# A change to a kernel

A Trainium2 kernel in Tile. Each change is traced through the code before it is run; then its result is given, and at the end why.

## The reference

~~~python
import jax, jax.numpy as jnp
from jax import lax
import numpy as np
D_MODEL = 1024
BATCH = 1
SEQ = 1024
DEPTH = 1
CHUNK = 128
GM_GROUPS = 8
GM_WIDTH = 512
GM_GROUP_DIM = GM_WIDTH // GM_GROUPS
N_HEADS = 8
N_KV_HEADS = 2
HEAD_DIM = 64
Q_PER_KV = N_HEADS // N_KV_HEADS
Q_WIDTH = N_HEADS * HEAD_DIM
KV_WIDTH = N_KV_HEADS * HEAD_DIM
WINDOW = 128
BLOCK = 128
N_BRANCH = 2
D_FF = ((-(-8 * D_MODEL // 3) + 255) // 256) * 256
IN_WIDTH = 2 * GM_WIDTH + Q_WIDTH + 2 * KV_WIDTH + N_BRANCH * D_MODEL
N_MOD = 6
EPS = 1e-6
NEG_INF = -1e30
kernel_name = "hybrid_gmlp_swa_alibi_adaln_encoder"
def rmsnorm(x, gain):
    xf = x.astype(jnp.float32)
    y = xf * lax.rsqrt(jnp.mean(xf * xf, axis=-1, keepdims=True) + EPS)
    return (y * gain.astype(jnp.float32)).astype(x.dtype)
def alibi_slopes():
    h = jnp.arange(1, N_HEADS + 1, dtype=jnp.float32)
    return jnp.exp2(-8.0 * h / N_HEADS)
def gmlp_branch(u, v, v_gain, w_s, b_s):
    b, s, _ = u.shape
    u = jax.nn.gelu(u)
    v = rmsnorm(jax.nn.gelu(v), v_gain)
    v = v.reshape(b, s // CHUNK, CHUNK, GM_GROUPS, GM_GROUP_DIM)
    mixed = jnp.einsum('gts,bnsgc->bntgc', w_s, v) + b_s.T[None, None, :, :, None]
    return u * mixed.reshape(b, s, GM_WIDTH)
def window_attention_branch(q, k, v, q_gain, k_gain, sink):
    b, s, _ = q.shape
    nb = s // BLOCK
    q = rmsnorm(q.reshape(b, s, N_HEADS, HEAD_DIM), q_gain)
    k = rmsnorm(k.reshape(b, s, N_KV_HEADS, HEAD_DIM), k_gain)
    v = v.reshape(b, s, N_KV_HEADS, HEAD_DIM)
    qb = q.reshape(b, nb, BLOCK, N_KV_HEADS, Q_PER_KV, HEAD_DIM)
    def band(t):
        tp = jnp.pad(t, ((0, 0), (BLOCK, BLOCK), (0, 0), (0, 0)))
        tp = tp.reshape(b, nb + 2, BLOCK, N_KV_HEADS, HEAD_DIM)
        return jnp.concatenate([tp[:, :-2], tp[:, 1:-1], tp[:, 2:]], axis=2)
    kb, vb = band(k), band(v)
    logits = jnp.einsum('bnqkgd,bnskd->bnkgqs', qb, kb).astype(jnp.float32) * (HEAD_DIM ** -0.5)
    qi = jnp.arange(BLOCK)[:, None]
    kj = jnp.arange(3 * BLOCK)[None, :]
    dist = jnp.abs(kj - BLOCK - qi)
    kpos = jnp.arange(nb)[:, None] * BLOCK - BLOCK + jnp.arange(3 * BLOCK)[None, :]
    valid = (dist <= WINDOW)[None] & ((kpos >= 0) & (kpos < s))[:, None, :]
    slopes = alibi_slopes().reshape(N_KV_HEADS, Q_PER_KV)
    bias = -slopes[:, :, None, None] * dist.astype(jnp.float32)[None, None]
    logits = jnp.where(valid[None, :, None, None], logits + bias[None, None], NEG_INF)
    sink_logit = jnp.broadcast_to(
        sink.astype(jnp.float32).reshape(1, 1, N_KV_HEADS, Q_PER_KV, 1, 1),
        logits.shape[:-1] + (1,))
    probs = jax.nn.softmax(jnp.concatenate([logits, sink_logit], axis=-1), axis=-1)[..., :-1]
    out = jnp.einsum('bnkgqs,bnskd->bnqkgd', probs.astype(vb.dtype), vb)
    return out.reshape(b, s, Q_WIDTH)
def hybrid_layer(x, c, w_ada, b_ada, norm1_g, w_in, gm_v_g, gm_w_s, gm_b_s,
                 q_norm_g, k_norm_g, attn_sink, w_a, w_b, w_o, norm2_g,
                 w_ffn_in, w_ffn_out):
    mod = jax.nn.silu(c) @ w_ada + b_ada
    sh1, sc1, gt1, sh2, sc2, gt2 = jnp.split(mod[:, None, :], N_MOD, axis=-1)
    h = rmsnorm(x, norm1_g) * (1.0 + sc1) + sh1
    z = h @ w_in
    cuts = np.cumsum([GM_WIDTH, GM_WIDTH, Q_WIDTH, KV_WIDTH, KV_WIDTH, D_MODEL]).tolist()
    u, v, q, k, va, gate_a, gate_b = jnp.split(z, cuts, axis=-1)
    a_out = gmlp_branch(u, v, gm_v_g, gm_w_s, gm_b_s) @ w_a
    b_out = window_attention_branch(q, k, va, q_norm_g, k_norm_g, attn_sink) @ w_b
    merged = jax.nn.sigmoid(gate_a) * a_out + jax.nn.sigmoid(gate_b) * b_out
    x = x + gt1 * (merged @ w_o)
    h2 = rmsnorm(x, norm2_g) * (1.0 + sc2) + sh2
    f_gate, f_up = jnp.split(h2 @ w_ffn_in, 2, axis=-1)
    x = x + gt2 * ((jax.nn.silu(f_gate) * f_up) @ w_ffn_out)
    return x
def setup_inputs(seed: int = 0) -> dict:
    key = jax.random.key(seed)
    ks = jax.random.split(key, 20)
    f32 = jnp.float32
    def nrm(k, shape, scale):
        return jax.random.normal(k, shape, f32) * scale
    def gain(k, shape):
        return 1.0 + 0.02 * jax.random.normal(k, shape, f32)
    L, D = DEPTH, D_MODEL
    return {
        "x": nrm(ks[0], (BATCH, SEQ, D), 1.0),
        "c": nrm(ks[1], (BATCH, D), 1.0),
        "w_ada": nrm(ks[2], (L, D, N_MOD * D), 0.5 * D ** -0.5),
        "b_ada": nrm(ks[3], (L, N_MOD * D), 0.02),
        "norm1_g": gain(ks[4], (L, D)),
        "w_in": nrm(ks[5], (L, D, IN_WIDTH), D ** -0.5),
        "gm_v_g": gain(ks[6], (L, GM_WIDTH)),
        "gm_w_s": nrm(ks[7], (L, GM_GROUPS, CHUNK, CHUNK), CHUNK ** -0.5),
        "gm_b_s": gain(ks[8], (L, GM_GROUPS, CHUNK)),
        "q_norm_g": gain(ks[9], (L, HEAD_DIM)),
        "k_norm_g": gain(ks[10], (L, HEAD_DIM)),
        "attn_sink": nrm(ks[11], (L, N_HEADS), 0.5),
        "w_a": nrm(ks[12], (L, GM_WIDTH, D), GM_WIDTH ** -0.5),
        "w_b": nrm(ks[13], (L, Q_WIDTH, D), Q_WIDTH ** -0.5),
        "w_o": nrm(ks[14], (L, D, D), D ** -0.5),
        "norm2_g": gain(ks[15], (L, D)),
        "w_ffn_in": nrm(ks[16], (L, D, 2 * D_FF), D ** -0.5),
        "w_ffn_out": nrm(ks[17], (L, D_FF, D), D_FF ** -0.5),
    }
def reference(x, c, w_ada, b_ada, norm1_g, w_in, gm_v_g, gm_w_s, gm_b_s,
              q_norm_g, k_norm_g, attn_sink, w_a, w_b, w_o, norm2_g,
              w_ffn_in, w_ffn_out):
    for l in range(DEPTH):
        x = hybrid_layer(x, c, w_ada[l], b_ada[l], norm1_g[l], w_in[l], gm_v_g[l],
                         gm_w_s[l], gm_b_s[l], q_norm_g[l], k_norm_g[l], attn_sink[l],
                         w_a[l], w_b[l], w_o[l], norm2_g[l], w_ffn_in[l], w_ffn_out[l])
    return x
_drawn_inputs = setup_inputs
def setup_inputs(seed=0):
    import zlib
    import numpy as np
    out = dict(_drawn_inputs(seed))
    spreads = {}
    factors = {'b_ada': 2.792,
     'norm1_g': 8.0,
     'gm_v_g': 8.0,
     'gm_b_s': 8.0,
     'q_norm_g': 8.0,
     'k_norm_g': 8.0,
     'attn_sink': 8.0,
     'norm2_g': 8.0}
    for name, (base, spread) in spreads.items():
        noise = np.random.default_rng([zlib.crc32(name.encode()), seed]).standard_normal(out[name].shape)
        drawn = base * np.exp(spread * noise) if base else spread * noise
        out[name] = __import__('jax').numpy.asarray(drawn.astype(out[name].dtype))
    for name, factor in factors.items():
        out[name] = (out[name] * factor).astype(out[name].dtype)
    return out
~~~

## The kernel

This version passes the check below. Parts that the changes do not touch are left out, as marked.

~~~python
from contextlib import ExitStack
import concourse.bass as bass
import concourse.tile as tile
from concourse import mybir
from concourse.masks import make_identity
from concourse._compat import with_exitstack
F32 = mybir.dt.float32
F32R = mybir.dt.float32r
BF16 = mybir.dt.bfloat16
AF = mybir.ActivationFunctionType
ALU = mybir.AluOpType
AX = mybir.AxisListType
PSUM = bass.MemoryType.PSUM
P = 128
D = 1024
S = 1024
KT = D // P
HALF = 512
NT = HALF // P
NB = S // P
GW = 512
GROUPS = 8
HD = 64
NH = 8
NKV = 2
QPK = NH // NKV
DFF = 2816
NF = DFF // P
EPS = 1e-6
NEG = -1e30
UNIT = 1024
@with_exitstack
def kernel_body(
# ... lines 34 to 60 stand in the diff
    outT: bass.AP,
):
    nc = tc.nc
    V, A, G, T = nc.vector, nc.scalar, nc.gpsimd, nc.tensor
    pool = lambda name, bufs=1, **kw: tc.tile_pool(name=name, bufs=bufs, **kw)
    const = ctx.enter_context(pool("const"))
# ... lines 67 to 73 stand in the diff
    n_names = [0]
    def nm(s):
        n_names[0] += 1
        return f"{s}_{n_names[0]}"
    def mm_bank():
        return psum.tile([P, 512], F32, tag="mm", name=nm("mm"))
    def at_bank():
# ... lines 81 to 86 stand in the diff
        )
    def hid():
        return hpool.tile([P, 2048], F32R, tag="h", name=nm("h")).rearrange(
            "p (a b) -> p a b", a=4
# ... lines 91 to 99 stand in the diff
        h = wpool.tile([P, UNIT], F32R, tag="wh", name=nm("wh"))
        l = wpool.tile([P, UNIT], F32R, tag="wl", name=nm("wl"))
        A.copy(h, r)
        (eng or V).tensor_tensor(l, r, h.bitcast(F32), op=ALU.subtract)
        return h, l
    def mm3(out, a, b, first, last):
        T.matmul(out, a[0], b[0], start=first, stop=False)
        T.matmul(out, a[0], b[1], start=False, stop=False)
        T.matmul(out, a[1], b[0], start=False, stop=last)
    def mm3t(out, a, b, first, last):
        T.matmul(out, a[0], b[0], start=first, stop=False)
        T.matmul(out, a[0], b[1], start=False, stop=False)
        T.matmul(out, a[1], b[0], start=False, stop=last)
    ident = const.tile([P, P], F32, tag="ident", name="ident")
    make_identity(nc, ident)
    identr = const.tile([P, P], F32R, tag="identr", name="identr")
# ... lines 116 to 139 stand in the diff
        )
        o = mod[:, col : col + 1]
        if gain is None:
            V.tensor_tensor(o, acc_mod[:, col : col + 1], bada[:, col : col + 1], op=ALU.add)
        else:
            V.scalar_tensor_tensor(
# ... lines 146 to 170 stand in the diff
               allow_small_or_imprecise_dtypes=True)
        V.tensor_scalar(d1[:, :384], d0[:, :384], -1.0, None, op0=ALU.mult)
        V.tensor_tensor(d0[:, :384], d0[:, :384], d1[:, :384], op=ALU.max)
        V.tensor_scalar(d1[:, :384], d0[:, :384], float(P), NEG, op0=ALU.is_gt, op1=ALU.mult)
        for h in range(NH):
            V.scalar_tensor_tensor(
                out=bias[:, h, :], in0=d0[:, :384], scalar=-(2.0 ** -(h + 1)),
# ... lines 178 to 193 stand in the diff
            ident.unsqueeze(1).to_broadcast([P, n, P]),
            r[:, :n].unsqueeze(2).to_broadcast([P, n, P]),
            op=ALU.mult,
# ... lines 197 to 205 stand in the diff
        else:
            q = tmp()
# ... lines 208 to 218 stand in the diff
        (eng or V).tensor_tensor(dl, src, dh.bitcast(F32), op=ALU.subtract)
    def kv_post(i, ps, vts):
        kk = small.tile([P, P], F32, tag="kk", name=nm("kk"), bufs=2)
        A.activation(kk, ps[:, :P], AF.Square)
        ms = sm(2, "kms")
        V.tensor_reduce(out=ms, in_=kk.rearrange("p (h d) -> p h d", d=HD), axis=AX.X, op=ALU.add)
# ... lines 225 to 231 stand in the diff
                in1=gqk, op0=ALU.mult, op1=ALU.mult,
            )
        V.tensor_copy(kd[:, :, 1, :], kd[:, :, 0, :])
        vt = attp.tile([P, 2, P], F32R, tag="vt", name=nm("vt"), bufs=5)
        split(ps[:, P : 2 * P], vt[:, 0, :], vt[:, 1, :])
        vts[i] = vt
        pt = at_bank()
        for h in range(NKV):
            T.transpose(pt[:, h * P : (h + 1) * P], kd[:, h].rearrange("p a b -> p (a b)"), ident)
        src = pt[:, : NKV * P].rearrange("p (h t) -> p h t", t=P)
        cols = slice(i * P, (i + 1) * P)
        A.copy(kbuf[:, 0, :, cols], src)
        V.tensor_tensor(kbuf[:, 1, :, cols], src, kbuf[:, 0, :, cols].bitcast(F32), op=ALU.subtract)
    def q_post(ps, qdst):
        qq = tmp()
        A.activation(qq, ps, AF.Square)
        ms = sm(NH, "qms")
        V.tensor_reduce(out=ms, in_=qq.rearrange("p (h d) -> p h d", d=HD), axis=AX.X, op=ALU.add)
        V.tensor_scalar(ms, ms, 1.0 / HD, EPS, op0=ALU.mult, op1=ALU.add)
        r = sm(NH, "qrs")
        G.tensor_tensor(r, ms, nhalf[:, :NH], op=ALU.pow)
        V.tensor_tensor(
            qq.rearrange("p (h d) -> p h d", d=HD), ps.rearrange("p (h d) -> p h d", d=HD),
# ... lines 255 to 328 stand in the diff
        + [(SH2 + i, None) for i in range(8)]
        + [(GT2 + i, None) for i in range(8)]
    )
    def ada_next(n):
# ... lines 333 to 409 stand in the diff
        oH = midt(F32R, 4)
# ... lines 411 to 447 stand in the diff
            for e in range(2):
                g = 2 * gp + e
                wc = slice(g * P, (g + 1) * P)
                pe = pg[:, e * 256 : (e + 1) * 256]
                mm3(pe, (ws[0][:, wc], ws[1][:, wc]), (vH[:, g, :], vL[:, g, :]), True, True)
                uu = ut[:, :, g * HD : (g + 1) * HD]
# ... lines 454 to 457 left out
        for ct in range(4):
            pt = at_bank()
            for t in range(NT):
                T.transpose(pt[:, t * P : (t + 1) * P], ut[:, t, ct * P : (ct + 1) * P], ident)
            split(pt, gH[:, ct, :], gL[:, ct, :])
        mH = [None, None]
        mL = [None, None]
        for d in range(KT):
            if d % 4 == 0:
# ... lines 467 to 512 stand in the diff
                mm3(pw, (wo[0][:, kc], wo[1][:, kc]),
                    (mH[k // 4][:, k % 4, :], mL[k // 4][:, k % 4, :]), k == 0, k == KT - 1)
            x1 = xr if hf == 0 else x1B[d // 4][:, d % 4, :]
            V.scalar_tensor_tensor(out=x1, in0=pw, scalar=mod[:, GT1 + d : GT1 + d + 1], in1=xr,
# ... lines 517 to 538 stand in the diff
        wg = unit(w_gate[f])
        wu = unit(w_up[f])
        for hf in range(2):
            pss = []
            for w in (wg, wu):
                pg = mm_bank()
                for k in range(KT):
                    kc = slice(k * P, (k + 1) * P)
# ... lines 547 to 551 left out
            cols = slice(hf * HALF, (hf + 1) * HALF)
            split(sg, gH[:, sl, cols], gL[:, sl, cols])
    def ffn_out(f0, gH, gL, last):
        ws = [unit(w_out[f0 + e]) for e in range(2)]
        for d in range(KT):
            dc = slice(d * P, (d + 1) * P)
            pos = [at_bank() for _ in range(2)]
            for e in range(2):
# ... lines 560 to 564 left out
                for hf in range(2):
                    cols = slice(hf * HALF, (hf + 1) * HALF)
                    T.matmul(pos[hf], wl[:, dc], gH[:, e, cols], start=False, stop=e == 1)
            for hf in range(2):
                x1 = x1s[hf][d // 4][:, d % 4, :]
                V.scalar_tensor_tensor(out=x1, in0=pos[hf], scalar=mod[:, GT2 + d : GT2 + d + 1],
                                       in1=x1, op0=ALU.mult, op1=ALU.add)
                if last:
                    nc.sync.dma_start(
                        outT[d * P : (d + 1) * P, hf * HALF : (hf + 1) * HALF], x1)
    pend = None
    for f0 in range(0, NF, 2):
        gH = fp.tile([P, 2, S], F32R, tag="gH", name=nm("gH"))
# ... lines 578 to 583 stand in the diff
    ffn_out(*pend, True)
def _layout(inputs):
    import numpy as np
    def ft(w):
        k, n = w.shape
        return w.reshape(k // 128, 128, n // 128, 128).transpose(2, 1, 0, 3).reshape(n // 128, 128, k)
# ... lines 590 to 597 stand in the diff
    x = a["x"][0]
    xt = x.T
# ... lines 600 to 628 stand in the diff
    }
    return {k: np.ascontiguousarray(v) for k, v in out.items()}
def kernel(**inputs):
    import numpy as _np
    import concourse.bacc as _bacc
# ... lines 634 to 638 left out
    for name, a in _layout(inputs).items():
        arrays[f"in_{name}_dram"] = a
        args.append(nc.dram_tensor(f"in_{name}_dram", a.shape, _mybir.dt.from_np(a.dtype), kind="ExternalInput").ap())
    args.append(nc.dram_tensor("out_0_dram", (1024, 1024), _mybir.dt.float32, kind="ExternalOutput").ap())
# ... lines 643 to 647 left out
~~~

## The check

Each version is built for the chip and then run in the instruction-level simulator with its race detector on. The run must end, and the outputs must be finite and agree with the reference within bounds. A version can fail by a data race, a semaphore race, a deadlock, NaN or inf, wrong values, a read of memory that it has not written, or a refusal by the build. The simulator fills memory that was never written with NaN and refuses most reads of bytes that still belong to an earlier tile. Tile gives a tile its slot at its first write; tiles of one tag take their slots in the order in which the code first writes them, while other ready work may be reordered; a deadlock over slots is found when the kernel is built.

## Change 1, to the kernel above

~~~diff
--- before.py
+++ after.py
@@ -34,27 +34,20 @@
     ctx: ExitStack,
     tc: tile.TileContext,
     xT: bass.AP,
-    xTh: bass.AP,
     c: bass.AP,
-    w_ada: bass.AP,
-    b_ada: bass.AP,
-    g1: bass.AP,
+    cols: bass.AP,
+    rowv: bass.AP,
+    w_ada1: bass.AP,
+    w_ada2: bass.AP,
     w_u: bass.AP,
     w_v: bass.AP,
     w_q: bass.AP,
     w_kv: bass.AP,
     w_ga: bass.AP,
     w_gb: bass.AP,
-    v_gain: bass.AP,
     w_s: bass.AP,
-    b_s: bass.AP,
-    q_gain: bass.AP,
-    k_gain: bass.AP,
-    sink: bass.AP,
-    w_a: bass.AP,
-    w_b: bass.AP,
+    w_ab: bass.AP,
     w_o: bass.AP,
-    g2: bass.AP,
     w_gate: bass.AP,
     w_up: bass.AP,
     w_out: bass.AP,
@@ -67,7 +60,7 @@
     wpool = ctx.enter_context(pool("wpool", 3))
     hpool = ctx.enter_context(pool("hpool", 4))
     mid = ctx.enter_context(pool("mid", 8))
-    t2 = ctx.enter_context(pool("t2", 5))
+    t2 = ctx.enter_context(pool("t2", 4))
     small = ctx.enter_context(pool("small", 4))
     dram = ctx.enter_context(tc.tile_pool(name="dram", bufs=1, space=bass.MemoryType.DRAM))
     psum = ctx.enter_context(pool("psum", 4, space=PSUM))
@@ -81,6 +74,8 @@
         return psum.tile([P, 512], F32, tag="at", name=nm("at"))
     def tmp(dt=F32):
         return t2.tile([P, 512], dt, tag="t2", name=nm("t2"))
+    def stream(tag):
+        return t2.tile([P, 512], F32, tag=tag, name=nm(tag), bufs=2)
     def midt(dt, shape):
         return mid.tile([P, 2048], dt, tag="mid", name=nm("mid")).rearrange(
             "p (a b) -> p a b", a=shape
@@ -91,9 +86,13 @@
         )
     def sm(n, name):
         return small.tile([P, n], F32, tag=name, name=nm(name))
+    def load(dst, src):
+        tc.keep_in_program_order(nc.sync.dma_start(dst, src))
+    def store(dst, src):
+        nc.gpsimd.dma_start(dst, src)
     def raw_unit(src):
         r = wpool.tile([P, UNIT], F32, tag="raw", name=nm("raw"))
-        nc.sync.dma_start(r, src)
+        load(r, src)
         return r
     def unit(src, eng=None):
         r = raw_unit(src)
@@ -116,24 +115,27 @@
     V.tensor_copy(identr, ident)
     ones = const.tile([P, P], F32, tag="ones", name="ones")
     V.memset(ones, 1.0)
+    zeros = const.tile([P, P], F32R, tag="zeros", name="zeros")
+    V.tensor_scalar(zeros, ones, 0.0, None, op0=ALU.mult)
     nhalf = const.tile([P, 16], F32, tag="nhalf", name="nhalf")
     V.memset(nhalf, -0.5)
+    cc = const.tile([P, 72], F32, tag="cc", name="cc")
+    bada, g1c, g2c, bsT = cc[:, :48], cc[:, 48:56], cc[:, 56:64], cc[:, 64:72]
+    badap = const.tile([P, 48], F32, tag="badap", name="badap")
     silu_c = const.tile([P, D], F32, tag="silu_c", name="silu_c")
-    nc.scalar.dma_start(silu_c, c.partition_broadcast(P))
-    A.activation(silu_c, silu_c, AF.Silu)
-    bada = const.tile([P, 48], F32, tag="bada", name="bada")
-    nc.scalar.dma_start(bada, b_ada)
-    g1c = const.tile([P, KT], F32, tag="g1c", name="g1c")
-    nc.scalar.dma_start(g1c, g1)
-    g2c = const.tile([P, KT], F32, tag="g2c", name="g2c")
-    nc.scalar.dma_start(g2c, g2)
-    badap = const.tile([P, 48], F32, tag="badap", name="badap")
-    V.tensor_scalar(badap, bada, 1.0, None, op0=ALU.add)
+    def silu_cond():
+        crow = wpool.tile([P, UNIT], F32, tag="raw", name="crow")[0:1, :]
+        load(crow, c.unsqueeze(0))
+        load(cc, cols)
+        V.tensor_scalar(badap, bada, 1.0, None, op0=ALU.add)
+        for i in range(2):
+            pc = at_bank()
+            T.matmul(pc, ones[0:1, :], crow[:, i * 512 : (i + 1) * 512], start=True, stop=True)
+            A.activation(silu_c[:, i * 512 : (i + 1) * 512], pc, AF.Silu)
     mod = const.tile([P, 48], F32, tag="mod", name="mod")
     acc_mod = const.tile([P, 48], F32, tag="acc_mod", name="acc_mod")
     SH1, SC1, GT1, SH2, SC2, GT2 = (8 * i for i in range(6))
-    def ada(col, gain=None):
-        r = raw_unit(w_ada[col])
+    def ada(r, col, gain=None):
         V.scalar_tensor_tensor(
             out=r, in0=r, scalar=1.0, in1=silu_c, op0=ALU.mult, op1=ALU.mult,
             accum_out=acc_mod[:, col : col + 1],
@@ -146,25 +148,26 @@
                 out=o, in0=acc_mod[:, col : col + 1], scalar=badap[:, col : col + 1],
                 in1=gain, op0=ALU.add, op1=ALU.mult,
             )
+    def ada_pair(k):
+        r = midt(F32, 2)
+        load(r.rearrange("p a b -> p (a b)"), w_ada1[k])
+        ada(r[:, 0, :], SC1 + k, g1c[:, k : k + 1])
+        ada(r[:, 1, :], SH1 + k)
     x1d = dram.tile([D, HALF], F32, tag="x1d", name="x1d")
     apool_ctx = ExitStack()
     apool = apool_ctx.enter_context(pool("apool"))
     attp = apool_ctx.enter_context(pool("attp", 6))
-    vgain = apool.tile([P, GW], F32, tag="vgain", name="vgain")
-    nc.scalar.dma_start(vgain, v_gain.partition_broadcast(P))
-    gq = apool.tile([P, HD], F32, tag="gq", name="gq")
-    nc.scalar.dma_start(gq, q_gain.partition_broadcast(P))
-    gk = apool.tile([P, HD], F32, tag="gk", name="gk")
-    nc.scalar.dma_start(gk, k_gain.partition_broadcast(P))
+    rows = apool.tile([P, GW + 2 * HD + NH], F32, tag="rows", name="rows")
+    vgain, gq, gk = rows[:, :GW], rows[:, GW : GW + HD], rows[:, GW + HD : GW + 2 * HD]
+    sinkb = rows[:, GW + 2 * HD :]
     gqk = apool.tile([P, HD], F32, tag="gqk", name="gqk")
-    V.scalar_tensor_tensor(out=gqk, in0=gq, scalar=HD ** -0.5, in1=gk, op0=ALU.mult, op1=ALU.mult)
-    bsT = apool.tile([P, GROUPS], F32, tag="bsT", name="bsT")
-    nc.scalar.dma_start(bsT, b_s)
-    sinkb = apool.tile([P, NH], F32, tag="sinkb", name="sinkb")
-    nc.scalar.dma_start(sinkb, sink.partition_broadcast(P))
     nsink = apool.tile([P, NH], F32, tag="nsink", name="nsink")
-    V.tensor_scalar(nsink, sinkb, -1.0, None, op0=ALU.mult)
     bias = apool.tile([P, NH, 384], BF16, tag="bias", name="bias")
+    def attention_constants():
+        load(rows, rowv.partition_broadcast(P))
+        tc.keep_in_program_order(V.scalar_tensor_tensor(
+            out=gqk, in0=gq, scalar=HD ** -0.5, in1=gk, op0=ALU.mult, op1=ALU.mult))
+        V.tensor_scalar(nsink, sinkb, -1.0, None, op0=ALU.mult)
     def build_bias():
         d0, d1 = tmp(), tmp()
         G.iota(d0[:, :384], pattern=[[1, 384]], base=-P, channel_multiplier=-1,
@@ -178,16 +181,20 @@
                 in1=d1[:, :384], op0=ALU.mult, op1=ALU.add,
             )
     kbuf = apool.tile([P, 2, NKV, 5 * P], F32R, tag="kbuf", name="kbuf")
-    def row_rstd(ss, n, inv):
-        pt = at_bank()
-        for i in range(n):
-            T.transpose(pt[:, i * P : (i + 1) * P], ss[:, i * P : (i + 1) * P], ident)
-        ms = sm(4, "ms")
-        V.tensor_reduce(out=ms[:, :n], in_=pt[:, : n * P].rearrange("p (i t) -> p i t", t=P),
-                        axis=AX.X, op=ALU.add)
-        r = sm(4, "rs")
-        V.tensor_scalar(ms[:, :n], ms[:, :n], inv, EPS, op0=ALU.mult, op1=ALU.add)
+    def col_rstd(ss, n, r):
+        ms = sm(5, "ms")
+        for lo in range(0, n, 4):
+            m = min(4, n - lo)
+            pt = at_bank()
+            for i in range(m):
+                c = (lo + i) * P
+                T.transpose(pt[:, i * P : (i + 1) * P], ss[:, c : c + P], ident)
+            V.tensor_reduce(out=ms[:, lo : lo + m],
+                            in_=pt[:, : m * P].rearrange("p (i t) -> p i t", t=P),
+                            axis=AX.X, op=ALU.add)
+        V.tensor_scalar(ms[:, :n], ms[:, :n], 1.0 / D, EPS, op0=ALU.mult, op1=ALU.add)
         G.tensor_tensor(r[:, :n], ms[:, :n], nhalf[:, :n], op=ALU.pow)
+    def spread(r, n):
         dg = tmp()
         V.tensor_tensor(
             dg[:, : n * P].rearrange("p (i t) -> p i t", t=P),
@@ -197,9 +204,10 @@
         )
         bc = at_bank()
         T.matmul(bc[:, : n * P], ones, dg[:, : n * P], start=True, stop=True)
-        rb = tmp()
-        A.copy(rb[:, : n * P], bc[:, : n * P])
-        return rb
+        return bc[:, : n * P]
+    def ss_tile():
+        return small.tile([P, 640], F32, tag="ss", name=nm("ss"), bufs=1)
+    rcol = [const.tile([P, 5], F32, tag=f"rcol{i}", name=f"rcol{i}") for i in range(4)]
     def sumsq(src, first, ss):
         if first:
             A.activation(ss, src, AF.Square)
@@ -208,11 +216,10 @@
             A.activation(q, src, AF.Square)
             V.tensor_tensor(ss, ss, q, op=ALU.add)
     def modulate(src, rb, k, sc, sh, hH, hL):
-        xr = tmp()
-        V.scalar_tensor_tensor(out=xr, in0=src, scalar=mod[:, sc + k : sc + k + 1], in1=rb,
+        V.scalar_tensor_tensor(out=src, in0=src, scalar=mod[:, sc + k : sc + k + 1], in1=rb,
                                op0=ALU.mult, op1=ALU.mult)
-        A.activation(hH, xr, AF.Identity, bias=mod[:, sh + k : sh + k + 1])
-        V.scalar_tensor_tensor(out=hL, in0=xr, scalar=mod[:, sh + k : sh + k + 1],
+        A.activation(hH, src, AF.Identity, bias=mod[:, sh + k : sh + k + 1])
+        V.scalar_tensor_tensor(out=hL, in0=src, scalar=mod[:, sh + k : sh + k + 1],
                                in1=hH.bitcast(F32), op0=ALU.add, op1=ALU.subtract)
     def split(src, dh, dl, eng=None):
         A.copy(dh, src)
@@ -225,7 +232,7 @@
         V.tensor_scalar(ms, ms, 1.0 / HD, EPS, op0=ALU.mult, op1=ALU.add)
         r = sm(2, "krs")
         G.tensor_tensor(r, ms, nhalf[:, :2], op=ALU.pow)
-        kd = small.tile([P, NKV, 2, HD], F32, tag="kd", name=nm("kd"), bufs=2)
+        kd = small.tile([P, NKV, 2, HD], F32, tag="kd", name=nm("kd"), bufs=1)
         for h in range(NKV):
             V.scalar_tensor_tensor(
                 out=kd[:, h, 0, :], in0=ps[:, h * HD : (h + 1) * HD], scalar=r[:, h : h + 1],
@@ -255,74 +262,77 @@
             r.unsqueeze(2).to_broadcast([P, NH, HD]), op=ALU.mult,
         )
         q3 = qq.rearrange("p (h d) -> p h d", d=HD)
-        qhl = attp.tile([P, NH, 2, HD], F32R, tag="qhl", name=nm("qhl"), bufs=1)
-        A.copy(qhl[:, :, 0, :], q3)
-        V.tensor_tensor(qhl[:, :, 1, :], q3, qhl[:, :, 0, :].bitcast(F32), op=ALU.subtract)
         for g in range(2):
+            qg = q3[:, g * 4 : g * 4 + 4, :]
+            qhl = attp.tile([P, 512], F32R, tag="pt", name=nm("qhl"), bufs=6)
+            q4 = qhl.rearrange("p (h a d) -> p h a d", a=2, d=HD)
+            A.copy(q4[:, :, 0, :], qg)
+            V.tensor_tensor(q4[:, :, 1, :], qg, q4[:, :, 0, :].bitcast(F32), op=ALU.subtract)
             pt = at_bank()
             for j in range(4):
                 T.transpose(pt[:, j * P : (j + 1) * P].bitcast(F32R),
-                            qhl[:, g * 4 + j].rearrange("p a b -> p (a b)"), identr)
+                            qhl[:, j * P : (j + 1) * P], identr)
             A.copy(qdst[:, g * 4 : g * 4 + 4, :], pt.rearrange("p (h t) -> p h t", t=P))
-    def attention(b, i, koff, qs, vts, oH, oL):
+    def window(b, koff):
         lo = max(b - 1, 0)
         hi = min(b + 1, NB - 1)
-        nsb = hi - lo + 1
+        return lo - koff, hi - lo + 1, (lo - b + 1) * P
+    def scores(b, koff, kv, qs):
+        lo, nsb, c0 = window(b, koff)
         n = nsb * P
-        c0 = (lo - b + 1) * P
-        kc = slice((lo - koff) * P, (lo - koff) * P + n)
-        for kv in range(NKV):
-            mx = sm(QPK, "mx")
-            lbs = []
+        kc = slice(lo * P, lo * P + n)
+        mx = sm(QPK, "mx")
+        lbs = []
+        for j in range(QPK):
+            h = kv * QPK + j
+            ps = at_bank()
+            T.matmul(ps[:, :n], qs[:, h, :], kbuf[:, 0, kv, kc], start=True, stop=False)
+            T.matmul(ps[:, :n], qs[:, h, :], kbuf[:, 1, kv, kc], start=False, stop=True)
+            lb = attp.tile([P, 384], F32, tag="lb", name=nm("lb"), bufs=7)
+            V.tensor_tensor_reduce(
+                out=lb[:, :n], in0=ps[:, :n], in1=bias[:, h, c0 : c0 + n], op0=ALU.add,
+                op1=ALU.max, scale=1.0, scalar=-3.0e38, accum_out=mx[:, j : j + 1],
+            )
+            lbs.append(lb)
+        hs = slice(kv * QPK, (kv + 1) * QPK)
+        nmx = sm(QPK, "nmx")
+        V.scalar_tensor_tensor(out=nmx, in0=mx, scalar=-1.0, in1=nsink[:, hs],
+                               op0=ALU.mult, op1=ALU.min)
+        es = sm(QPK, "es")
+        V.tensor_tensor(es, sinkb[:, hs], nmx, op=ALU.add)
+        den = sm(QPK, "den")
+        for j in range(QPK):
+            A.activation(lbs[j][:, :n], lbs[j][:, :n], AF.Exp, bias=nmx[:, j : j + 1],
+                         accum_out=den[:, j : j + 1])
+        A.activation(es, es, AF.Exp)
+        V.tensor_tensor(den, den, es, op=ALU.add)
+        V.reciprocal(den, den)
+        for j in range(QPK):
+            V.tensor_scalar(lbs[j][:, :n], lbs[j][:, :n], den[:, j : j + 1], None, op0=ALU.mult)
+        return lbs
+    def values(b, koff, kv, lbs, vts, i, oH, oL):
+        lo, nsb, _ = window(b, koff)
+        pts = []
+        for sb in range(nsb):
+            pt = at_bank()
             for j in range(QPK):
-                h = kv * QPK + j
-                ps = at_bank()
-                T.matmul(ps[:, :n], qs[:, h, :], kbuf[:, 0, kv, kc], start=True, stop=False)
-                T.matmul(ps[:, :n], qs[:, h, :], kbuf[:, 1, kv, kc], start=False, stop=True)
-                lb = attp.tile([P, 384], F32, tag="lb", name=nm("lb"), bufs=7)
-                V.tensor_tensor_reduce(
-                    out=lb[:, :n], in0=ps[:, :n], in1=bias[:, h, c0 : c0 + n], op0=ALU.add,
-                    op1=ALU.max, scale=1.0, scalar=-3.0e38, accum_out=mx[:, j : j + 1],
-                )
-                lbs.append(lb)
-            hs = slice(kv * QPK, (kv + 1) * QPK)
-            nmx = sm(QPK, "nmx")
-            V.scalar_tensor_tensor(out=nmx, in0=mx, scalar=-1.0, in1=nsink[:, hs],
-                                   op0=ALU.mult, op1=ALU.min)
-            es = sm(QPK, "es")
-            V.tensor_tensor(es, sinkb[:, hs], nmx, op=ALU.add)
-            A.activation(es, es, AF.Exp)
-            den = sm(QPK, "den")
-            for j in range(QPK):
-                A.activation(lbs[j][:, :n], lbs[j][:, :n], AF.Exp, bias=nmx[:, j : j + 1],
-                             accum_out=den[:, j : j + 1])
-            V.tensor_tensor(den, den, es, op=ALU.add)
-            V.reciprocal(den, den)
-            for j in range(QPK):
-                V.tensor_scalar(lbs[j][:, :n], lbs[j][:, :n], den[:, j : j + 1], None,
-                                op0=ALU.mult)
-            pts = []
-            for sb in range(nsb):
-                pt = at_bank()
-                for j in range(QPK):
-                    T.transpose(pt[:, j * P : (j + 1) * P], lbs[j][:, sb * P : (sb + 1) * P], ident)
-                pH = attp.tile([P, 512], F32R, tag="pt", name=nm("pH"), bufs=6)
-                pL = attp.tile([P, 512], F32R, tag="pt", name=nm("pL"), bufs=6)
-                split(pt, pH, pL)
-                pts.append((pH, pL))
-            po = at_bank()
-            for sb in range(nsb):
-                vt = vts[lo + sb - koff]
-                mm3(po, (vt[:, 0, :], vt[:, 1, :]), pts[sb], sb == 0, sb == nsb - 1)
-            rows = slice(kv * HD, (kv + 1) * HD)
-            src = po[rows, :].rearrange("p (j t) -> p j t", t=P)
-            cols = slice(i * P, (i + 1) * P)
-            split(src, oH[rows, :, cols], oL[rows, :, cols])
-    build_bias()
+                T.transpose(pt[:, j * P : (j + 1) * P], lbs[j][:, sb * P : (sb + 1) * P], ident)
+            pH = attp.tile([P, 512], F32R, tag="pt", name=nm("pH"), bufs=6)
+            pL = attp.tile([P, 512], F32R, tag="pt", name=nm("pL"), bufs=6)
+            split(pt, pH, pL)
+            pts.append((pH, pL))
+        po = at_bank()
+        for sb in range(nsb):
+            vt = vts[lo + sb]
+            mm3(po, (vt[:, 0, :], vt[:, 1, :]), pts[sb], sb == 0, sb == nsb - 1)
+        rows = slice(kv * HD, (kv + 1) * HD)
+        src = po[rows, :].rearrange("p (j t) -> p j t", t=P)
+        cols = slice(i * P, (i + 1) * P)
+        split(src, oH[rows, :, cols], oL[rows, :, cols])
     halo_v = {}
-    ss1 = [None, None]
     x1B = []
     h2 = [None, None]
+    h_next = []
     ada_queue = (
         [(GT1 + i, None) for i in range(8)]
         + [(SC2 + i, g2c[:, i : i + 1]) for i in range(8)]
@@ -333,77 +343,116 @@
         for _ in range(n):
             if ada_queue:
                 col, gain = ada_queue.pop(0)
-                ada(col, gain)
+                ada(raw_unit(w_ada2[col - GT1]), col, gain)
+    def x_rows(hf, k):
+        return xT[k * P : (k + 1) * P, hf * HALF : (hf + 1) * HALF]
     def half(hf):
         base = hf * NT
         koff = 0 if hf == 0 else NT - 1
-        xt = [midt(F32, 4) for _ in range(2)]
-        ss = tmp()
-        for q in range(2):
-            nc.sync.dma_start(xt[q].rearrange("p a b -> p (a b)"), xT[hf, q])
-            for k in range(4):
-                sumsq(xt[q][:, k, :], q == 0 and k == 0, ss)
-        rb = row_rstd(ss, NT, 1.0 / D)
-        hH = [hid(), hid()]
-        hL = [hid(), hid()]
         if hf == 0:
-            xh = midt(F32, 16)
+            xt = [midt(F32, 1) for _ in range(3)]
+            xt = [x[:, 0, : 3 * 640].rearrange("p (k t) -> p k t", t=640) for x in xt]
             hl4 = midt(F32R, 16)
-        wq, wk = {}, {}
+            acc = None
+            ss = ss_tile()
+            for j in range(3):
+                n = min(3, KT - 3 * j)
+                load(xt[j][:, :n, :],
+                     xT[3 * j * P : (3 * j + n) * P, :640].rearrange("(k p) t -> p k t", p=P))
+            for j in range(3):
+                n = min(3, KT - 3 * j)
+                sqt = midt(F32, 1)[:, 0, : 3 * 640].rearrange("p (k t) -> p k t", t=640)
+                A.activation(sqt[:, :n, :], xt[j][:, :n, :], AF.Square)
+                for k in range(n):
+                    if acc is not None:
+                        V.tensor_tensor(ss, acc, sqt[:, k, :], op=ALU.add)
+                    acc = ss if acc is not None else sqt[:, k, :]
+                if j == 1:
+                    silu_cond()
+            col_rstd(ss, NT + 1, rcol[0])
+            rb4p = spread(rcol[0][:, NT : NT + 1], 1)
+            rb4 = tmp()[:, :P]
+            A.copy(rb4, rb4p)
+            rb = spread(rcol[hf], NT)
+            hH = [hid(), hid()]
+            hL = [hid(), hid()]
+        else:
+            hH, hL = h_next
+        nkv = NT + 1 - 2 * hf
         qps = [mm_bank() for _ in range(NT)]
-        kps = [at_bank() for _ in range(NT - hf)]
+        kbk = [at_bank() for _ in range(3)]
+        if hf == 0:
+            ada_pair(0)
+            wq0 = unit(w_q[0], G)
+            kps = [kbk[t // 2][:, (t % 2) * 256 : (t % 2 + 1) * 256] for t in range(nkv)]
+            for t in range(2):
+                T.matmul(kbk[t], zeros, wq0[0][:, :512], start=True, stop=False)
+        else:
+            kps = [kbk[t][:, :256] for t in range(nkv)]
         for k in range(KT):
             if hf == 0:
-                ada(SC1 + k, g1c[:, k : k + 1])
-                ada(SH1 + k)
-            modulate(xt[k // 4][:, k % 4, :], rb, k, SC1, SH1, hH[k // 4][:, k % 4, :],
-                     hL[k // 4][:, k % 4, :])
-            if k % 2 == 0:
-                wq = unit(w_q[k // 2])
+                if k < KT - 1:
+                    ada_pair(k + 1)
+                xk = xt[k // 3][:, k % 3, :HALF]
+                x4 = xt[k // 3][:, k % 3, HALF:]
+                modulate(xk, rb, k, SC1, SH1, hH[k // 4][:, k % 4, :], hL[k // 4][:, k % 4, :])
+                modulate(x4, rb4, k, SC1, SH1, hl4[:, k, :], hl4[:, KT + k, :])
+            if k == 0 and hf == 0:
+                wq = wq0
+            elif k % 2 == 0:
+                wq = unit(w_q[k // 2], G)
             if k % 4 == 0:
-                wk = unit(w_kv[k // 4])
+                wk = unit(w_kv[k // 4], G)
+            sts = []
             for t in range(NT):
                 cols = slice(t * P, (t + 1) * P)
-                st = (hH[k // 4][:, k % 4, cols], hL[k // 4][:, k % 4, cols])
+                sts.append((hH[k // 4][:, k % 4, cols], hL[k // 4][:, k % 4, cols]))
                 o = (k % 2) * 512
-                mm3t(qps[t], st, (wq[0][:, o : o + 512], wq[1][:, o : o + 512]), k == 0, k == KT - 1)
-                if t >= hf:
-                    o = (k % 4) * 256
-                    mm3t(kps[t - hf][:, :256], st, (wk[0][:, o : o + 256], wk[1][:, o : o + 256]),
-                         k == 0, k == KT - 1)
+                mm3t(qps[t], sts[t], (wq[0][:, o : o + 512], wq[1][:, o : o + 512]), k == 0,
+                     k == KT - 1)
+            if hf == 0:
+                sts.append((hl4[:, k, :], hl4[:, KT + k, :]))
+            else:
+                sts = sts[1:]
+            o = (k % 4) * 256
+            for t in range(nkv):
+                mm3t(kps[t], sts[t], (wk[0][:, o : o + 256], wk[1][:, o : o + 256]),
+                     k == 0 and not (hf == 0 and t < 4),
+                     k == KT - 1 and not (hf == 0 and t in (0, 2)))
+        if hf == 0:
+            attention_constants()
+            build_bias()
         vts = {}
         if hf == 1:
             G.tensor_copy(kbuf[:, :, :, 0 : 2 * P], kbuf[:, :, :, 3 * P : 5 * P].bitcast(F32))
             vts[0], vts[1] = halo_v[3], halo_v[4]
         qs = [midt(F32R, 16), midt(F32R, 16)]
-        for t in range(NT - hf):
-            kv_post(t + 2 * hf, kps[t], vts)
+        kraw = []
+        for b in range(3):
+            w = 512 if hf == 0 and b < 2 else 256
+            r = attp.tile([P, 512], F32, tag="pt", name=nm("kraw"), bufs=6)
+            (V.tensor_copy if b % 2 else A.copy)(r[:, :w], kbk[b][:, :w])
+            kraw += [r[:, i : i + 256] for i in range(0, w, 256)]
+        qraw = midt(F32, 4)
         for t in range(NT):
-            q_post(qps[t], qs[t // 2][:, (t % 2) * 8 : (t % 2) * 8 + 8, :])
+            (V.tensor_copy if t % 2 else A.copy)(qraw[:, t, :], qps[t])
+        def project(w, ps, ks=range(KT)):
+            for k in ks:
+                if k % 2 == 0:
+                    wu = unit(w[k // 2], G)
+                o = (k % 2) * 512
+                for t in range(NT):
+                    cols = slice(t * P, (t + 1) * P)
+                    mm3t(ps[t], (hH[k // 4][:, k % 4, cols], hL[k // 4][:, k % 4, cols]),
+                         (wu[0][:, o : o + 512], wu[1][:, o : o + 512]), k == 0, k == KT - 1)
+        vps = [mm_bank() for _ in range(NT)]
+        project(w_v, vps, range(0, 4))
+        for t in range(nkv):
+            kv_post(t + 2 * hf, kraw[t], vts)
         if hf == 0:
-            nc.sync.dma_start(xh.rearrange("p a b -> p (a b)")[:, : KT * P], xTh)
-            xh3 = xh[:, :KT, :]
-            sq = xh[:, KT:, :]
-            A.activation(sq, xh3, AF.Square)
-            s4 = tmp()
-            V.tensor_reduce(out=s4[:, :P], in_=sq.rearrange("p k t -> p t k"), axis=AX.X, op=ALU.add)
-            r4 = row_rstd(s4, 1, 1.0 / D)
-            for k in range(KT):
-                V.scalar_tensor_tensor(out=xh3[:, k, :], in0=xh3[:, k, :],
-                                       scalar=mod[:, SC1 + k : SC1 + k + 1], in1=r4[:, :P],
-                                       op0=ALU.mult, op1=ALU.mult)
-            V.tensor_tensor(xh3, xh3, mod[:, SH1 : SH1 + KT].unsqueeze(2).to_broadcast([P, KT, P]),
-                            op=ALU.add)
-            split(xh3, hl4[:, :KT, :], hl4[:, KT:, :])
-            k4 = at_bank()
-            for k in range(KT):
-                if k % 4 == 0:
-                    wk = unit(w_kv[k // 4])
-                o = (k % 4) * 256
-                mm3t(k4[:, :256], (hl4[:, k, :], hl4[:, KT + k, :]),
-                     (wk[0][:, o : o + 256], wk[1][:, o : o + 256]), k == 0, k == KT - 1)
-            kv_post(NT, k4, vts)
             halo_v.update(vts)
+        for t in range(NT):
+            q_post(qraw[:, t, :], qs[t // 2][:, (t % 2) * 8 : (t % 2) * 8 + 8, :])
         vH = midt(F32R, GROUPS)
         vL = midt(F32R, GROUPS)
         ut = midt(F32, NT)
@@ -411,37 +460,30 @@
         oL = midt(F32R, 4)
         gH = midt(F32R, 4)
         gL = midt(F32R, 4)
-        def project(w, ps):
-            for k in range(KT):
-                if k % 2 == 0:
-                    wu = unit(w[k // 2], G)
-                o = (k % 2) * 512
-                for t in range(NT):
-                    cols = slice(t * P, (t + 1) * P)
-                    mm3t(ps[t], (hH[k // 4][:, k % 4, cols], hL[k // 4][:, k % 4, cols]),
-                         (wu[0][:, o : o + 512], wu[1][:, o : o + 512]), k == 0, k == KT - 1)
-        def att(i):
-            attention(base + i, i, koff, qs[i // 2][:, (i % 2) * 8 : (i % 2) * 8 + 8, :], vts, oH, oL)
-        att(0)
-        att(1)
-        ps = [mm_bank() for _ in range(NT)]
-        project(w_v, ps)
+        held = None
+        for i in range(NT):
+            for kv in range(NKV):
+                lbs = scores(base + i, koff, kv, qs[i // 2][:, (i % 2) * 8 : (i % 2) * 8 + 8, :])
+                if held is not None:
+                    values(*held)
+                held = (base + i, koff, kv, lbs, vts, i, oH, oL)
+        values(*held)
+        ps = vps
+        project(w_v, ps, range(4, KT))
         for t in range(NT):
-            vg, jk = tmp(), tmp()
+            vg = tmp()
             A.activation(vg, ps[t], AF.Gelu_apprx_tanh)
             r = sm(1, "vr")
-            A.activation(jk, vg, AF.Square, accum_out=r)
+            A.activation(ps[t], vg, AF.Square, accum_out=r)
             V.tensor_scalar(r, r, 1.0 / GW, EPS, op0=ALU.mult, op1=ALU.add)
             G.tensor_tensor(r, r, nhalf[:, :1], op=ALU.pow)
             V.scalar_tensor_tensor(out=vg, in0=vg, scalar=r, in1=vgain, op0=ALU.mult, op1=ALU.mult)
             cs = slice(t * HD, (t + 1) * HD)
             split(vg.rearrange("p (g d) -> p g d", d=HD), vH[:, :, cs], vL[:, :, cs])
-        att(2)
         ps = [mm_bank() for _ in range(NT)]
         project(w_u, ps)
         for t in range(NT):
             A.activation(ut[:, t, :], ps[t], AF.Gelu_apprx_tanh)
-        att(3)
         ws = unit(w_s)
         for gp in range(GROUPS // 2):
             pg = at_bank()
@@ -467,46 +509,46 @@
                 mH[d // 4] = midt(F32R, 4)
                 mL[d // 4] = midt(F32R, 4)
             ms = []
-            for (wg, wbr, br, nme) in ((w_ga, w_a, (gH, gL), "a"), (w_gb, w_b, (oH, oL), "b")):
-                if d % 2 == 0:
-                    if nme == "a":
-                        wA = unit(wbr[d // 2], G)
-                    else:
-                        wB = unit(wbr[d // 2], G)
-                wbu = wA if nme == "a" else wB
-                wgu = unit(wg[d])
+            wg1 = unit(w_ga[d])
+            wab = unit(w_ab[d], G)
+            wg2 = unit(w_gb[d])
+            for (wg, o, br) in ((wg1, 0, (gH, gL)), (wg2, 512, (oH, oL))):
                 pg = mm_bank()
                 for k in range(KT):
                     kc = slice(k * P, (k + 1) * P)
-                    mm3(pg, (wgu[0][:, kc], wgu[1][:, kc]),
+                    mm3(pg, (wg[0][:, kc], wg[1][:, kc]),
                         (hH[k // 4][:, k % 4, :], hL[k // 4][:, k % 4, :]), k == 0, k == KT - 1)
                 sg = tmp()
                 A.activation(sg, pg, AF.Sigmoid)
                 pb = mm_bank()
                 for k in range(4):
-                    o = (d % 2) * 512 + k * P
-                    mm3(pb, (wbu[0][:, o : o + P], wbu[1][:, o : o + P]),
+                    kc = slice(o + k * P, o + (k + 1) * P)
+                    mm3(pb, (wab[0][:, kc], wab[1][:, kc]),
                         (br[0][:, k, :], br[1][:, k, :]), k == 0, k == 3)
                 V.tensor_tensor(sg, sg, pb, op=ALU.mult)
                 ms.append(sg)
             G.tensor_tensor(ms[0], ms[0], ms[1], op=ALU.add)
             split(ms[0], mH[d // 4][:, d % 4, :], mL[d // 4][:, d % 4, :])
-            ada_next(1 if hf == 0 else 2)
+            ada_next(2)
+            if hf == 0:
+                xk = stream("hs")
+                load(xk, x_rows(1, d))
+                if d == 0:
+                    ssn = ss_tile()[:, :HALF]
+                sumsq(xk, d == 0, ssn)
+        if hf == 0:
+            col_rstd(ssn, NT, rcol[1])
+            rb = spread(rcol[1], NT)
+            h_next.extend([[hid(), hid()], [hid(), hid()]])
         if hf == 1:
-            rbA = row_rstd(ss1[0], NT, 1.0 / D)
+            rbA = spread(rcol[2], NT)
             h2[0] = ([hid(), hid()], [hid(), hid()])
-            for k in range(KT):
-                xa = tmp()
-                nc.sync.dma_start(xa, x1d[k * P : (k + 1) * P, :])
-                modulate(xa, rbA, k, SC2, SH2, h2[0][0][k // 4][:, k % 4, :],
-                         h2[0][1][k // 4][:, k % 4, :])
             x1B.extend([midt(F32, 4), midt(F32, 4)])
-        ss = const.tile([P, 512], F32, tag=f"ss1_{hf}", name=f"ss1_{hf}")
-        ss1[hf] = ss
+        ss = ss_tile()[:, :HALF]
         for d in range(KT):
             wo = unit(w_o[d])
-            xr = tmp()
-            nc.sync.dma_start(xr, xT[hf, d // 4][:, (d % 4) * 512 : (d % 4 + 1) * 512])
+            xr = stream("xs")
+            load(xr, x_rows(hf, d))
             pw = mm_bank()
             for k in range(KT):
                 kc = slice(k * P, (k + 1) * P)
@@ -517,22 +559,33 @@
                                    op0=ALU.mult, op1=ALU.add)
             sumsq(x1, d == 0, ss)
             if hf == 0:
-                nc.sync.dma_start(x1d[d * P : (d + 1) * P, :], x1)
-                ada_next(1)
+                store(x1d[d * P : (d + 1) * P, :], x1)
+            xk = stream("hs")
+            if hf == 0:
+                load(xk, x_rows(1, d))
+                modulate(xk, rb, d, SC1, SH1, h_next[0][d // 4][:, d % 4, :],
+                         h_next[1][d // 4][:, d % 4, :])
+            else:
+                load(xk, x1d[d * P : (d + 1) * P, :])
+                modulate(xk, rbA, d, SC2, SH2, h2[0][0][d // 4][:, d % 4, :],
+                         h2[0][1][d // 4][:, d % 4, :])
+        col_rstd(ss, NT, rcol[2 + hf])
     half(0)
     half(1)
     ada_next(99)
     apool_ctx.close()
     fp = ctx.enter_context(pool("ffn", 2))
-    rbB = row_rstd(ss1[1], NT, 1.0 / D)
+    rbB = spread(rcol[3], NT)
     h2[1] = ([midt(F32R, 4), midt(F32R, 4)], [midt(F32R, 4), midt(F32R, 4)])
     for k in range(KT):
         modulate(x1B[k // 4][:, k % 4, :], rbB, k, SC2, SH2, h2[1][0][k // 4][:, k % 4, :],
                  h2[1][1][k // 4][:, k % 4, :])
-    x1A = [midt(F32, 4), midt(F32, 4)]
-    for q in range(2):
-        nc.sync.dma_start(x1A[q], x1d[q * HALF : (q + 1) * HALF, :].rearrange("(a p) t -> p a t", p=P))
-    x1s = (x1A, x1B)
+    x1s = [None, x1B]
+    def load_x1A():
+        x1A = [midt(F32, 4), midt(F32, 4)]
+        for q in range(2):
+            load(x1A[q], x1d[q * HALF : (q + 1) * HALF, :].rearrange("(a p) t -> p a t", p=P))
+        x1s[0] = x1A
     def h2s(hf, k):
         return h2[hf][0][k // 4][:, k % 4, :], h2[hf][1][k // 4][:, k % 4, :]
     def ffn_in(f, gH, gL, sl):
@@ -578,6 +631,8 @@
         gL = fp.tile([P, 2, S], F32R, tag="gL", name=nm("gL"))
         for e in range(2):
             ffn_in(f0 + e, gH, gL, e)
+            if f0 == 0 and e == 0:
+                load_x1A()
             if e == 0 and pend is not None:
                 ffn_out(*pend, False)
         pend = (f0, gH, gL)
@@ -590,8 +645,6 @@
     def tm(w, kk):
         k, n = w.shape
         return w.reshape(k // 128 // kk, kk, 128, n).transpose(0, 2, 1, 3).reshape(-1, 128, kk * n)
-    def pair(w):
-        return w.reshape(4, 128, 4, 2, 128).transpose(2, 1, 3, 0, 4).reshape(4, 128, 1024)
     def col(v):
         return v.reshape(-1, 128).T
     a = {k: np.asarray(v) for k, v in inputs.items()}
@@ -600,29 +653,25 @@
     w_in = a["w_in"][0]
     w_b = a["w_b"][0].reshape(2, 4, 64, 1024).transpose(1, 0, 2, 3).reshape(512, 1024)
     w_f = a["w_ffn_in"][0]
+    ada = a["w_ada"][0].T.reshape(6, 8, 128, 1024)
     out = {
-        "xT": xt.reshape(2, 4, 128, 2, 512).transpose(3, 0, 2, 1, 4).reshape(2, 2, 128, 2048),
-        "xTh": xt[:, 512:640].reshape(8, 128, 128).transpose(1, 0, 2).reshape(128, 1024),
+        "xT": xt,
         "c": a["c"][0],
-        "w_ada": a["w_ada"][0].T.reshape(48, 128, 1024),
-        "b_ada": col(a["b_ada"][0]),
-        "g1": col(a["norm1_g"][0]),
+        "cols": np.concatenate([col(a["b_ada"][0]), col(a["norm1_g"][0]), col(a["norm2_g"][0]),
+                                a["gm_b_s"][0].T], axis=1),
+        "rowv": np.concatenate([a["gm_v_g"][0], a["q_norm_g"][0], a["k_norm_g"][0],
+                                a["attn_sink"][0]]),
+        "w_ada1": ada[[1, 0]].transpose(1, 2, 0, 3).reshape(8, 128, 2048),
+        "w_ada2": ada[2:].reshape(32, 128, 1024),
         "w_u": tm(w_in[:, 0:512], 2),
         "w_v": tm(w_in[:, 512:1024], 2),
         "w_q": tm(w_in[:, 1024:1536], 2),
         "w_kv": tm(w_in[:, 1536:1792], 4),
         "w_ga": ft(w_in[:, 1792:2816]),
         "w_gb": ft(w_in[:, 2816:3840]),
-        "v_gain": a["gm_v_g"][0],
         "w_s": a["gm_w_s"][0].transpose(2, 0, 1).reshape(128, 1024),
-        "b_s": a["gm_b_s"][0].T,
-        "q_gain": a["q_norm_g"][0],
-        "k_gain": a["k_norm_g"][0],
-        "sink": a["attn_sink"][0],
-        "w_a": pair(a["w_a"][0]),
-        "w_b": pair(w_b),
+        "w_ab": np.concatenate([ft(a["w_a"][0]), ft(w_b)], axis=2),
         "w_o": ft(a["w_o"][0]),
-        "g2": col(a["norm2_g"][0]),
         "w_gate": ft(w_f[:, :2816]),
         "w_up": ft(w_f[:, 2816:]),
         "w_out": a["w_ffn_out"][0].reshape(22, 128, 1024),
~~~

### Trace

1. The diff in order.
- Arguments: `cols`, `rowv`, `w_ada1`, `w_ada2`, `w_ab` replace small inputs.
- Pools: `t2` goes 5 to 4, with new tags `hs` and `xs` (2 each). `load` is kept in program order, and `store` is on gpsimd.
- Constants: `zeros`, `cc`, `silu_cond`, `rows`, and `ada_pair` on a `mid` tile.
- `row_rstd` becomes `col_rstd` plus `spread`, whose result stays in PSUM. `ss` has one slot and `rcol` four tiles.
- `modulate` writes into `src` instead of a `tmp()`.
- `kd` has 1 buffer; `qhl` moves to tag `pt`. Attention splits into `scores` and `values`.
- `half`: x in three 640-column groups, k/v sums packed in `kbk`, `h_next`, the merged branch loop, the w_o loop with modulation.
- FFN: `load_x1A` moves inside. Layout is repacked.

2. Layout. The dict order xT, c, cols, rowv, w_ada1, w_ada2, w_u ... w_ab, w_o, w_gate matches the signature. `cols` is 48+8+8+8 = 72 columns, equal to `cc`. `rowv` is 512+64+64+8 = 648, equal to `rows`. `ada[[1, 0]]` puts scale first, matching `SC1 + k` from `r[:, 0, :]`. `w_ada2[col - GT1]` starts at 16-16 = 0 and ends at 47-16 = 31 of 32. `w_ab` holds w_a at 0:512 and w_b at 512:1024, matching `o`. All indices agree.

3. Does any constant get read before it is written? `silu_cond` runs at j == 1, before `ada_pair(0)`, and fills `cc`, `badap` and `silu_c`. `attention_constants` and `build_bias` run before the first `kv_post`. The free name `cols` in `silu_cond` is the kernel argument, since the slices named `cols` are local to other functions. Writers come first.

4. PSUM packing. For half 0, five k/v outputs of 256 columns use banks kbk[0], kbk[1], kbk[2]. Could a start in the second half of a bank clear the first half's bits? The Trainium skill (PSUM) states that a first matmul clears bits for the whole 2 KiB bank. Here `T.matmul(kbk[t], zeros, wq0[0][:, :512], start=True, stop=False)` writes zeros to all 512 columns of banks 0 and 1, and `k == 0 and not (hf == 0 and t < 4)` gives start=False to t = 0..3. They add onto zero. t = 4 starts its own bank. In half 1, three outputs have three separate banks and start at k = 0. The sums are right; the withheld stop on t = 0 and 2 changes no data.

5. Bank counts. Tag `at` has 4: in half 0's k loop `rb` holds one and `kbk` three, exactly 4, and nothing in that loop asks for another. `rb4p` is copied to SBUF first. In the w_o loop one `at` bank is held by `rb` or `rbA`, and `col_rstd` takes one more. Tag `mm`: `qps` is copied to `qraw` before `vps` is written; `vps` then lives through attention, which uses only `at`. No cycle.

6. `mid` slots, 8. Half 0 start: xt 3, sqt at most 3, then hl4 1 with ada pairs in the other 4. Attention: qs 2, oH, oL, with qraw dying after `q_post`. Then oH, oL, vH, vL, ut, gH, gL = 7. Merge: oH, oL, gH, gL plus four m tiles = 8. FFN: h2[1] 4, x1B 2, x1A 2 = 8. It fits. `h` tag: `h_next` is first written after the merge loop's last read of hH/hL, so 4 slots suffice; h2[0] follows in half 1.

7. Weight tiles: wg1, wab, wg2 need three `wh` and three `wl`, exactly 3. Live `t2` tiles in the merge loop are two `sg` plus one square, below 4.

8. SBUF change: t2 and streams +6144, ss +2560, zeros +512, qhl -4096, ss1 -4096, kd -1024, about zero net. No space question arises.

9. Modulation factors. The queue issues 16 in half 0's merge loop (GT1, SC2) and 16 in half 1's (SH2, GT2). The w_o loop of half 0 reads GT1, and that of half 1 reads SC2 and SH2. Both are ready. rcol[2] is written at the end of half 0 and read in half 1.

10. x1d: `store(x1d[d * P ...], x1)` on gpsimd, read later by sync loads. It is a tracked DRAM tile, so the reads carry a wait on the store's completion.

11. In-place `modulate`: `V.scalar_tensor_tensor(out=src, in0=src, ...)`. Who reads `src` afterwards, caller by caller? Half 0's `xk`, `x4`: squares were taken from xt before, in `A.activation(sqt...)`, and the w_o residual reloads through `x_rows`. Harmless. The `hs` tiles `xk` in both w_o loops are separate loads from `x1`; in the merge loop another `hs` tile feeds the squares. Harmless.

12. The last caller is in the FFN setup: `modulate(x1B[k // 4][:, k % 4, :], rbB, k, SC2, SH2, ...)`. `x1B` is half 1's post-attention residual, written by the w_o loop with `out=x1`. For k = 0, x1B[0][:, 0, :] becomes x1 * mod[SC2] * rstd; the same at k = 3 and at k = 7 with x1B[1][:, 3, :]. All eight blocks are overwritten.

13. Does anything restore x1B? `x1s = [None, x1B]`, and `load_x1A` reloads only entry 0 from x1d; half 1 never stores x1. `ffn_out` then does `x1 = x1s[hf][d // 4][:, d % 4, :]` and adds with `in1=x1`. For hf = 1 the residual base is the normalized, scaled x1. Previously the product went to a separate `xr`, so x1B survived.

14. Size of the error: mod[SC2] is norm2_g, about 8, times (1 + sc2), so tokens 512..1023 carry a residual scaled by about 8*(1+sc2)/rms. The values stay finite, and the overwrite is ordered after the split reads, so no race appears.

15. Forecast: steps 4, 5 and 10 close the build and ordering concerns. The overwrite in step 12 occurs on every schedule and makes half of the output wrong by far more than rounding. Wrong values are expected first.

Verdict before the run: it gives wrong values (chance of passing: 3 in 100).

### Result

The version gave wrong values.

~~~text
output 0 (1, 1024, 1024): relative error 2.546e-01 (under 2e-2 is asked for); farthest at (0, 784, 232): -50.09482955932617 for -169.56983947753906
~~~

## Trying a fix

Step 12 found the fault: the FFN setup's `modulate` overwrites `x1B`. The error 2.546e-01 and the pair -50.09482955932617 for -169.56983947753906 fit the wrong residual. Index 784 is likely a token, hence in half 1. Only this caller needs its source kept, so it gets a separate product tile.

~~~diff
--- before.py
+++ after.py
@@ -216,9 +216,10 @@
             A.activation(q, src, AF.Square)
             V.tensor_tensor(ss, ss, q, op=ALU.add)
-    def modulate(src, rb, k, sc, sh, hH, hL):
-        V.scalar_tensor_tensor(out=src, in0=src, scalar=mod[:, sc + k : sc + k + 1], in1=rb,
+    def modulate(src, rb, k, sc, sh, hH, hL, dst=None):
+        xr = src if dst is None else dst
+        V.scalar_tensor_tensor(out=xr, in0=src, scalar=mod[:, sc + k : sc + k + 1], in1=rb,
                                op0=ALU.mult, op1=ALU.mult)
-        A.activation(hH, src, AF.Identity, bias=mod[:, sh + k : sh + k + 1])
-        V.scalar_tensor_tensor(out=hL, in0=src, scalar=mod[:, sh + k : sh + k + 1],
+        A.activation(hH, xr, AF.Identity, bias=mod[:, sh + k : sh + k + 1])
+        V.scalar_tensor_tensor(out=hL, in0=xr, scalar=mod[:, sh + k : sh + k + 1],
                                in1=hH.bitcast(F32), op0=ALU.add, op1=ALU.subtract)
     def split(src, dh, dl, eng=None):
@@ -580,5 +581,5 @@
     for k in range(KT):
         modulate(x1B[k // 4][:, k % 4, :], rbB, k, SC2, SH2, h2[1][0][k // 4][:, k % 4, :],
-                 h2[1][1][k // 4][:, k % 4, :])
+                 h2[1][1][k // 4][:, k % 4, :], tmp())
     x1s = [None, x1B]
     def load_x1A():
~~~

`x1B` now keeps the residual until `ffn_out` adds to it, and the other callers still work in place. The new risk is eight more `t2` tiles in four slots. Each is read only by its own two split instructions, which wait on no later `t2` tile, so no cycle arises, and the tag already exists, so no space is added. A second numeric fault hidden behind the first remains possible but was not found. Chance of passing: 92 in 100.

The patched version passed the check.

The pass confirms that `x1B` has to survive the FFN setup. The patch cures the fault: the product goes to a `tmp()` tile, so half 1's residual is only read there. It gives up the in-place product for this one caller and takes `t2` slots instead. Copying `x1B` to a temporary tile before the call would also do. The two hunks were tested only together, and the patched version was not run on a chip.

## Why change 1 failed

The rule comes from the code: `x1B` holds half 1's residual and must survive until `ffn_out` reads it through `in1=x1`. Before the change, `modulate` put its product in its own `xr = tmp()`, so every caller's source stayed intact. A chip would be harmed too, because the failing program computes the wrong sum in any order (not run).

The trace in hindsight. The forecast before the run was right. Step 12 decided it, and step 13 holds: half 1 is never reloaded. Step 14 is false where it says "the overwrite is ordered after the split reads". The first instruction of `modulate` overwrites `src`, and the reads that form `hH` and `hL` come after it and need the product. Step 1 is loose where it says that the new arguments replace small inputs: `w_ada1`, `w_ada2` and `w_ab` replace the weight matrices `w_ada`, `w_a` and `w_b`. This does not touch the verdict. The other numbers recount: step 8's listed changes sum to 0 bytes, step 9's queue gives 16 and 16, and step 6's FFN total is 8. The patched version keeps the layout, banks and queues of steps 2 to 10 and passed the check with them.

To carry over. When a helper is changed to write its result over its input, follow every caller's input tile to its last later read, and check that a tile whose old value is still needed is reloaded or left untouched.
